# A change to a kernel

A Trainium2 kernel in Tile. Each change is traced through the code before it is run; then its result is given, and at the end why.

## The inputs

From the reference program:

~~~python
D_MODEL = 1024
BATCH = 1
SEQ = 512
DEPTH = 2
CHUNK = 64
N_META = 16
Q_BLOCK = 128
PAD = Q_BLOCK - N_META
N_A_LAYERS = DEPTH // 2
N_B_LAYERS = DEPTH - N_A_LAYERS
RMS_EPS = 1e-6
GN_EPS = 1e-5
ROPE_THETA = 10000.0
MASK_VALUE = -1e30
RET_HEADS = 4
RET_QK_DIM = D_MODEL // RET_HEADS
RET_V_DIM = 2 * D_MODEL // RET_HEADS
RET_IN = 2 * RET_HEADS * RET_QK_DIM + 2 * RET_HEADS * RET_V_DIM
MLA_HEADS = 8
MLA_NOPE = 128
MLA_ROPE = 64
MLA_V = 128
MLA_Q_RANK = 768
MLA_KV_RANK = 512
FFN_HIDDEN = ((8 * D_MODEL + 3 * 256 - 1) // (3 * 256)) * 256
kernel_name = "yoco_retention_mla_meta_chunk_causal_trunk"
_drawn_inputs = setup_inputs
def setup_inputs(seed: int = 0) -> dict:
    key = jax.random.key(seed)
    ks = jax.random.split(key, 24)
    f32 = jnp.float32
    res = (2 * DEPTH) ** -0.5
    def w(k, shape, fan_in, scale=1.0):
        return jax.random.normal(k, shape, f32) * (fan_in ** -0.5) * scale
    def gain(k, shape):
        return 1.0 + 0.02 * jax.random.normal(k, shape, f32)
    return {
        "x": jax.random.normal(ks[0], (BATCH, SEQ, D_MODEL), f32),
        "meta": jax.random.normal(ks[1], (N_META, D_MODEL), f32),
        "norm_mix_g": gain(ks[2], (DEPTH, D_MODEL)),
        "norm_ffn_g": gain(ks[3], (DEPTH, D_MODEL)),
        "ret_w_in": w(ks[4], (N_A_LAYERS, D_MODEL, RET_IN), D_MODEL),
        "ret_gn_g": gain(ks[5], (N_A_LAYERS, RET_HEADS * RET_V_DIM)),
        "ret_w_o": w(ks[6], (N_A_LAYERS, RET_HEADS * RET_V_DIM, D_MODEL), RET_HEADS * RET_V_DIM, res),
        "mla_norm_kv_g": gain(ks[7], (D_MODEL,)),
        "mla_w_kv_a": w(ks[8], (D_MODEL, MLA_KV_RANK + MLA_ROPE), D_MODEL),
        "mla_kv_a_norm_g": gain(ks[9], (MLA_KV_RANK,)),
        "mla_w_kv_b": w(ks[10], (MLA_KV_RANK, MLA_HEADS * (MLA_NOPE + MLA_V)), MLA_KV_RANK),
        "mla_w_q_a": w(ks[11], (N_B_LAYERS, D_MODEL, MLA_Q_RANK), D_MODEL),
        "mla_q_a_norm_g": gain(ks[12], (N_B_LAYERS, MLA_Q_RANK)),
        "mla_w_q_b": w(ks[13], (N_B_LAYERS, MLA_Q_RANK, MLA_HEADS * (MLA_NOPE + MLA_ROPE)), MLA_Q_RANK),
        "mla_w_o": w(ks[14], (N_B_LAYERS, MLA_HEADS * MLA_V, D_MODEL), MLA_HEADS * MLA_V, res),
        "ffn_w1": w(ks[15], (DEPTH, D_MODEL, FFN_HIDDEN), D_MODEL),
        "ffn_w3": w(ks[16], (DEPTH, D_MODEL, FFN_HIDDEN), D_MODEL),
        "ffn_w2": w(ks[17], (DEPTH, FFN_HIDDEN, D_MODEL), FFN_HIDDEN, res),
        "final_g": gain(ks[18], (D_MODEL,)),
    }
def setup_inputs(seed=0):
    import zlib
    import numpy as np
    out = dict(_drawn_inputs(seed))
    spreads = {}
    factors = {'norm_mix_g': 4.311,
     'norm_ffn_g': 5.255,
     'ret_gn_g': 8.0,
     'mla_norm_kv_g': 8.0,
     'mla_kv_a_norm_g': 8.0,
     'mla_q_a_norm_g': 8.0,
     'final_g': 2.907}
    for name, (base, spread) in spreads.items():
        noise = np.random.default_rng([zlib.crc32(name.encode()), seed]).standard_normal(out[name].shape)
        drawn = base * np.exp(spread * noise) if base else spread * noise
        out[name] = __import__('jax').numpy.asarray(drawn.astype(out[name].dtype))
    for name, factor in factors.items():
        out[name] = (out[name] * factor).astype(out[name].dtype)
    return out
~~~

## The kernel

This version passes the check below. Parts that the changes do not touch are left out, as marked.

~~~python
from contextlib import ExitStack
from functools import partial
import numpy as np
import concourse.bacc as bacc
import concourse.bass as bass
import concourse.tile as tile
from concourse import mybir
from concourse.bass_utils import run_bass_kernel_spmd
F32 = mybir.dt.float32
F32R = mybir.dt.float32r
BF16 = mybir.dt.bfloat16
AF = mybir.ActivationFunctionType
ALU = mybir.AluOpType
AX = mybir.AxisListType
PSUM = bass.MemoryType.PSUM
P = 128
D = 1024
KD = D // P
SEQ = 512
META = 16
T = SEQ + META
HT = T // 2
CHUNK = 64
RH = 4
RDV = 512
MH = 8
NOPE = 128
ROPE = 64
QRANK = 768
KVRANK = 512
HID = 2816
KH = HID // P
XOFF = 144
TW = XOFF + SEQ
RMS_EPS = 1e-6
GN_EPS = 1e-5
MASK = -1e30
WC = 1024
RING = 3
EW = 4 * HT
RET_SLOTS = 45
MLA_SLOTS = 45
PARTS = (3, 3, 2, 3)
Q1, Q2, Q3, Q7, Q6, Q5, Q4 = range(7)
GAINS = {"mix0": (0, 8), "ffn0": (8, 8), "kv": (16, 8), "mix1": (24, 8), "ffn1": (32, 8),
         "final": (40, 8), "kva": (48, 4), "qa": (52, 6), "gn": (58, 16)}
NG = 74
FILL = ((0, 0, 2, 1, 2), (2, 0, 2, 0, 1), (1, 0, 2, 2, 1), (1, 0, 1, 1, 2),
        (0, 1, 1, 1, 2), (1, 1, 1, 1, 2), (0, 1, 2, 2, 2), (0, 1, 0, 2, 2))
def drain(steps):
    for _ in steps:
        pass
class Filler:
    def __init__(self, work):
        self.work = work
    def step(self):
        while self.work:
            first = next(iter(self.work))
            try:
                return next(self.work[first])
            except StopIteration:
                del self.work[first]
    def steps(self, n):
        for _ in range(n):
            self.step()
    def until(self, name):
        while name in self.work:
            first = next(iter(self.work))
            drain(self.work.pop(first))
class Head:
    def __init__(self, k, n, kn, v, vi, qn, qr, krh, krl):
        self.k, self.nc, self.n = k, k.nc, n
        self.kn, self.v, self.vi, self.qn, self.qr, self.krh, self.krl = kn, v, vi, qn, qr, krh, krl
        self.p = [None] * 4
        self.pm = k.meta_p[n % 2]
    def scores(self, i):
# ... lines 77 to 81 left out
        ps = self.k.ps()
        spans = [(0, max(nk, 256))] if nk <= 512 else [(0, HT), (HT, HT)]
        for b, (c0, w) in enumerate(spans):
            out = ps[:, b * 512 : b * 512 + w]
            cs = slice(c0, c0 + w)
            terms = [(qn[0], kn[0]), (qn[0], kn[1]), (qn[1], kn[0]), (self.qr, self.krh), (self.qr, self.krl)]
            m0 = nk - CHUNK - c0
            masked = 0 <= m0 < w
            for t, (x, y) in enumerate(terms):
                nc.tensor.matmul(out, x[:, qs], y[:, cs], start=t == 0, stop=t == 4 and not masked)
            if masked:
                nc.tensor.matmul(ps[:, b * 512 + m0 : b * 512 + m0 + CHUNK], self.k.ma, self.k.mb,
                                 start=False, stop=True)
        one = len(spans) == 1
        sv = ps[:, :nk] if one else self.k.halves(ps)
        p = self.p[i] = self.k.temp()
        pv = p[:, :nk] if one else self.k.two(p)
        mx = self.k.small.tile([P, 4], F32, tag="mx", name=self.k.name("mx"))
# ... lines 100 to 104 left out
    def weights(self, i):
        k, nc, p = self.k, self.nc, self.p[i]
        qs = slice(i * P, (i + 1) * P)
        if i == 0:
            self.ph, self.pl = ([k.wide(F32R)[:, : 2 * SEQ].rearrange("p (j q) -> p j q", j=2) for _ in range(2)]
                                for _ in range(2))
            for z in (self.ph, self.pl):
                nc.vector.memset(z[1].bitcast(F32)[:, 1, 256:384], 0.0)
        pt = k.ps()
        for j in range(i + 1):
            nc.tensor.transpose(pt[:, j * P : (j + 1) * P], p[:, META + j * P : META + (j + 1) * P], k.ident)
        nc.tensor.transpose(pt[:META, 512 : 512 + P], p[:, :META], k.ident)
        ptv = pt[:, : (i + 1) * P].rearrange("p (j q) -> p j q", q=P)
        for j in range(0, i + 1, 2):
            js = slice(0, min(2, i + 1 - j))
            k.split(self.ph[j // 2][:, js, qs], self.pl[j // 2][:, js, qs], ptv[:, j : min(j + 2, i + 1)])
        k.stacked(self.pm[:, qs], pt[:META, 512 : 512 + P], 64)
    def values(self):
        k, nc = self.k, self.nc
        po = k.ps()
        c = slice(self.vi * P, (self.vi + 1) * P)
        for j in range(4):
            vh, vl = (u[:, c] for u in self.v[j])
            q0 = min(j, 2) * P
            ph, pl = (z[j // 2][:, j % 2, q0:] for z in (self.ph, self.pl))
            for t, (x, y) in enumerate(((vh, ph), (vh, pl), (vl, ph))):
                nc.tensor.matmul(po[:, q0:SEQ], x, y, start=j == 0 and t == 0, stop=False)
        nc.tensor.matmul(po[:, :SEQ], self.v[4][:, c], self.pm[:, :SEQ], start=False, stop=True)
        pool = k.yp if self.n >= 2 else None
        hi, lo = k.slot(F32R, pool), k.slot(F32R, pool)
        k.split(hi[:, :SEQ], lo[:, :SEQ], po[:, :SEQ])
        return hi, lo
class Quad:
    def __init__(self, k, src, size):
        self.k, self.src, self.n, self.f = k, src, size * P, {}
    def part(self, j):
        return self.src[:, j * self.n : (j + 1) * self.n]
    def mid(self, c11, c12):
        pass
    def act(self):
        pass
    def fin(self, c2):
        pass
class Up(Quad):
    def __init__(self, k, src, size, m, x, hid, w):
        super().__init__(k, src, size)
        self.m, self.x, self.hid, self.w = m, x, hid, w
    def xs(self):
        return self.x
    def two(self, z):
        return z[:, : 2 * self.w].rearrange("p (h c) -> p h c", h=2)
    def mid(self, c11, c12):
        self.t = self.k.temp()
        for i, c in enumerate((c11, c12)):
            cs = slice(i * self.w, (i + 1) * self.w)
            self.k.tt(self.t[:, cs], c, self.k.r[:, cs], ALU.mult)
    def act(self):
        t = self.t[:, : 2 * self.w]
        self.k.nc.scalar.activation(out=t, in_=t, func=AF.Silu)
    def fin(self, c2):
        k, n = self.k, 2 * self.w
        u = self.k.temp()
        k.tt(self.two(u), c2, self.two(self.t), ALU.mult)
        if self.m % 2 == 0:
            k.vv = k.wide()[:, : 2 * n].rearrange("p (i c) -> p i c", i=2)
        k.tt(k.vv[:, self.m % 2], u[:, :n], k.acc[:, :n], ALU.mult)
        if self.m % 2:
            self.hid.append(k.vv)
class Down(Quad):
    def __init__(self, k, src, size, o, ops, first, done, full):
        super().__init__(k, src, size)
        self.o, self.ops, self.first, self.done, self.full = o, ops, first, done, full
    def xs(self):
        return [self.ops[j] for j in range(self.first, self.first + self.n // P)]
    def h(self, i):
        z = self.k.h[2 * self.o + i]
        return (z if self.full else z[:, META:]).rearrange("p (h c) -> p h c", h=2)
    def squares(self, i):
        if self.done and not self.full:
            m = 2 * self.o + i
            self.k.square_add(self.k.acc[:, :SEQ], self.k.h[m][:, META:], m == 0)
    def mid(self, c11, c12):
        h = self.h(0)
        self.k.tt(h[:, 0], c11, h[:, 0], ALU.add)
        self.k.tt(h[:, 1], c12, h[:, 1], ALU.add)
        self.squares(0)
    def fin(self, c2):
        h = self.h(1)
        self.k.tt(h, h, c2, ALU.subtract)
        self.squares(1)
class Kernel:
    def __init__(self, ctx, tc, a):
        self.tc, self.nc, self.a = tc, tc.nc, a
        nc = self.nc
        self.cp = ctx.enter_context(tc.tile_pool(name="const", bufs=1))
        self.small = ctx.enter_context(tc.tile_pool(name="small", bufs=6))
        self.tp = ctx.enter_context(tc.tile_pool(name="temps", bufs=4))
        self.open = {}
        self.n = 0
    def name(self, s):
        self.n += 1
        return f"{s}_{self.n}"
    def pool(self, name, side="left", bufs=1, space=None):
        kw = {"space": space} if space else {}
        self.n += 1
        c = self.tc.tile_pool(name=f"{name}{self.n}", bufs=bufs, side=side, reuse_waits="tile", **kw)
        self.open[name] = c
        return c.__enter__()
    def shut(self, *names):
        for n in names:
            self.open.pop(n).__exit__(None, None, None)
    def slot(self, dtype=F32, pool=None):
        return (pool or self.sp).tile([P, T], dtype, tag="slot", name=self.name("s"))
    def temp(self):
        return self.tp.tile([P, T], F32, tag="tmp", name=self.name("t"))
    def wide(self, dtype=F32):
        return self.tp.tile([P, EW], dtype, tag="wide", name=self.name("e"))
    def bank(self):
        return self.pp.tile([P, 512], F32, tag="bk", name=self.name("bk"))
    def ps(self):
        return self.pp.tile([P, 1024], F32, tag="ps", name=self.name("ps"))
    def const(self, shape, dtype=F32, name=None, src=None, eng=None):
        t = self.cp.tile(shape, dtype, tag=name, name=name)
        if src is not None:
            (eng or self.nc.gpsimd).dma_start(out=t, in_=src)
        return t
    @staticmethod
    def halves(ps):
        return ps.rearrange("p (h c) -> p h c", h=2)[:, :, :HT]
    @staticmethod
    def two(x):
        return x.rearrange("p (h c) -> p h c", h=2)
    def view(self, ps, full):
        return self.halves(ps) if full else ps[:, :SEQ]
    def cols(self, x, full):
        return self.two(x[:, :T]) if full else x[:, :SEQ]
    def tt(self, out, a, b, op):
        self.nc.vector.tensor_tensor(out=out, in0=a, in1=b, op=op)
    def split(self, hi, lo, src):
        self.nc.scalar.copy(out=hi, in_=src)
        self.tt(lo, src, hi.bitcast(F32), ALU.subtract)
    def stacked(self, dst, src, lo_at):
        hi_at = 96 - lo_at
        self.nc.scalar.copy(out=dst[:META], in_=src)
        self.tt(dst[lo_at : lo_at + META], src, dst[:META].bitcast(F32), ALU.subtract)
        self.nc.scalar.copy(out=dst[hi_at : hi_at + META], in_=src)
    def split_scaled(self, hi, lo, src, scale):
        self.nc.scalar.activation(out=hi, in_=src, func=AF.Copy, scale=scale)
        self.nc.vector.scalar_tensor_tensor(
            out=lo, in0=src, scalar=scale, in1=hi.bitcast(F32), op0=ALU.mult, op1=ALU.subtract)
    def raw(self):
        return self.wp.tile([P, WC], F32, tag="raw", name=self.name("raw"))
    def ring(self):
        return [self.wp.tile([P, WC], F32R, tag=t, name=self.name(t)) for t in ("whi", "wlo")]
    def weights(self, src, n=WC):
        raw, hi, lo = (z[:, :n] for z in (self.raw(), *self.ring()))
        self.nc.sync.dma_start(out=raw, in_=src)
        self.split(hi, lo, raw)
        return hi, lo
    def mm(self, ps, w, x, first, last, full):
        mm = self.nc.tensor.matmul
        for i, (p, q) in enumerate(((0, 0), (0, 1), (1, 0))):
            s, e = first and i == 0, last and i == 2
            if full:
                for h in range(2):
                    mm(ps[:, h * 512 : h * 512 + HT], w[p], x[q][:, h * HT : (h + 1) * HT], start=s, stop=e)
            else:
                mm(ps[:, :SEQ], w[p], x[q], start=s, stop=e)
    def gemm(self, src, m0, nm, x, full, chunk_k=8, evac=None, mid=None, mid_at=0, ready=()):
        nk = len(x)
        for m in range(m0, m0 + nm):
            ps = self.ps()
            for k0 in range(0, nk, chunk_k):
                k1 = min(nk, k0 + chunk_k)
                if ready:
                    hi, lo = ready.pop(0)
                else:
                    hi, lo = self.weights(src[m][:, k0 * P : k1 * P], (k1 - k0) * P)
                for k in range(k0, k1):
                    c = slice((k - k0) * P, (k - k0 + 1) * P)
                    self.mm(ps, (hi[:, c], lo[:, c]), self.pair(x[k], full), k == 0, k == nk - 1, full)
            if mid and m == m0 + mid_at:
                mid()
            evac(m, ps)
            yield
    def pair(self, x, full):
        n = T if full else SEQ
        return x[0][:, :n], x[1][:, :n]
    def square_add(self, acc, x, first):
        if first:
            self.nc.scalar.activation(out=acc, in_=x, func=AF.Square)
        else:
            t = self.temp()
            tv = t[:, : acc.shape[-1]]
            self.nc.scalar.activation(out=tv, in_=x, func=AF.Square)
            self.tt(acc, acc, tv, ALU.add)
    def parted(self, acc, full):
        n = T if full else SEQ
        hi, lo = self.slot(F32R), self.slot(F32R)
        self.split(hi[:, :n], lo[:, :n], acc[:, :n])
        return hi, lo
    def colsum(self, acc, full):
        ps = self.ps()
        n, w = (T, HT) if full else (SEQ, SEQ)
        one, acc = (self.ones_r, acc) if isinstance(acc, tuple) else (self.ones, (acc,))
        for i, z in enumerate(acc):
            for h in range(n // w):
                self.nc.tensor.matmul(ps[:, h * 512 : h * 512 + w], one, z[:, h * w : (h + 1) * w],
                                      start=i == 0, stop=i == len(acc) - 1)
        return ps
    def rstd(self, r, acc, n, eps, full):
        self.root(r, self.colsum(acc, full), n, eps, full)
    def root(self, r, ps, n, eps, full):
        rv = self.cols(r, full)
        self.nc.scalar.activation(out=rv, in_=self.view(ps, full), func=AF.Sqrt, scale=1.0 / n, bias=eps)
        w = T if full else SEQ
        self.nc.vector.reciprocal(out=r[:, :w], in_=r[:, :w])
    def g(self, name, i):
        o = GAINS[name][0] + i
        return self.gains[:, o : o + 1]
    def run(self):
        nc, a = self.nc, self.a
        self.h = [self.const([P, T], name=f"h{k}") for k in range(KD)]
        self.gains = self.const([P, P], name="gains", src=a["gains"], eng=nc.sync)
        self.ones = self.const([P, P], name="ones")
        nc.vector.memset(self.ones, 1.0)
        self.ones_r = self.const([P, P], F32R, name="ones_r")
        nc.vector.memset(self.ones_r.bitcast(F32), 1.0)
        self.eps_rms = self.const([P, 1], name="eps_rms")
        nc.vector.memset(self.eps_rms, RMS_EPS)
        self.eps_gn = self.const([P, 1], name="eps_gn")
        nc.vector.memset(self.eps_gn, GN_EPS)
        self.acc = self.const([P, T], name="acc")
        self.r = self.const([P, T], name="r")
        self.wp = self.pool("wp", bufs=RING)
        self.yp = self.pool("yp", "right", 8)
        self.metas("rm", KD)
        self.pp = self.pool("pp", bufs=4, space=PSUM)
        self.sp = self.pool("sp", bufs=RET_SLOTS)
        self.retention()
        self.shut("pp", "yp")
        self.ffn(0, True)
        self.yp = self.pool("yp", "right", 8)
        self.metas("mm", 4)
        self.pp = self.pool("pp", bufs=4, space=PSUM)
        self.sp = self.pool("sp", bufs=MLA_SLOTS)
        self.mla()
        self.shut("pp", "yp")
        self.ffn(1, False)
        self.shut("wp")
    def metas(self, name, n):
        pool = self.pool(name)
        make = lambda t, shape: pool.tile(shape, F32R, tag=t, name=self.name(t))
        self.meta_v = [make(f"meta_v{i}", [80, RDV]) for i in range(2)]
        self.meta_p = [make(f"meta_p{i}", [80, T]) for i in range(2)]
        self.xm = make("xm", [P, n, 48])
        for z in self.meta_v + self.meta_p + [self.xm]:
            self.nc.vector.memset(z.bitcast(F32), 0.0)
    def prep(self, k, name, full, pool=None):
        v = self.h[k] if full else self.h[k][:, META:]
        n = T if full else SEQ
        hi, lo = self.slot(F32R, pool), self.slot(F32R, pool)
        self.split_scaled(hi[:, :n], lo[:, :n], v, self.g(name, k))
        return hi, lo
    def prep_ffn(self, layer, k):
        full = layer == 0
        n = T if full else SEQ
        v = self.h[k] if full else self.h[k][:, META:]
        if k == 0:
            self.x = []
        if k % 2 == 0:
            self.vv = self.wide()[:, : 2 * n].rearrange("p (i c) -> p i c", i=2)
        self.nc.scalar.activation(out=self.vv[:, k % 2], in_=v, func=AF.Copy, scale=self.g(f"ffn{layer}", k))
        self.square_add(self.acc[:, :n], v, k == 0)
        if k % 2:
            self.x.extend(self.operands(self.xp, self.vv, n // 2))
    def retention(self):
# ... lines 382 to 384 left out
        for i in range(3):
            z = [self.raw(), *self.ring()]
            w.append([[t[:, h * 512 : (h + 1) * 512] for t in z] for h in range(2)])
        (nc.gpsimd).dma_start(out=self.h[0], in_=a["xT"][:, 0])
        for z, y in zip(w, src):
            nc.sync.dma_start(out=z[0][0], in_=y[:, 0:512])
        (nc.gpsimd).dma_start(out=self.h[1], in_=a["xT"][:, 1])
        (nc.gpsimd).dma_start(out=self.h[2], in_=a["xT"][:, 2])
        (nc.gpsimd).dma_start(out=self.h[3], in_=a["xT"][:, 3])
        for z, y in zip(w, src):
            nc.sync.dma_start(out=z[1][0], in_=y[:, 512:1024])
        (nc.gpsimd).dma_start(out=self.h[4], in_=a["xT"][:, 4])
        (nc.gpsimd).dma_start(out=self.h[5], in_=a["xT"][:, 5])
        (nc.gpsimd).dma_start(out=self.h[6], in_=a["xT"][:, 6])
        (nc.gpsimd).dma_start(out=self.h[7], in_=a["xT"][:, 7])
        pk, pq = [self.ps(), self.ps()], [self.ps()]
        x = []
        acc = self.slot()
        for k in range(KD):
            c = slice(k % 4 * P, (k % 4 + 1) * P)
            x.append(self.prep(k, "mix0", True))
            for ps, z in zip(pk + pq, w):
                raw, hi, lo = z[k // 4]
                self.split(hi[:, c], lo[:, c], raw[:, c])
                self.mm(ps, (hi[:, c], lo[:, c]), x[k], k == 0, k == KD - 1, True)
            self.square_add(acc, self.h[k], k == 0)
        ct, st = self.slot(), self.slot()
        nc.gpsimd.dma_start(out=ct, in_=a["trig"][:, 0])
        nc.gpsimd.dma_start(out=st, in_=a["trig"][:, 1])
        drain(self.gemm(a["w_q"], 1, 1, x, True, evac=lambda m, ps: pq.append(ps)))
        k, q = self.rotate(pk, ct, st), self.rotate(pq, ct, st)
        values = self.ret_values(0, x)
        next(values)
        self.meta_tiles(x)
        r = self.slot()
        ps = self.colsum(acc, True)
        rc = self.const([P, 5], name="rc")
        pc = ps[:, HT : HT + 5]
        for j in range(5):
            lo, n = (16 + P * j, P) if j < 4 else (0, META)
            nc.tensor.matmul(pc[:n, j : j + 1], acc[:, lo : lo + n], self.ones[:, 0:1], start=True, stop=True)
        nc.vector.memset(rc, 1.0)
        for lo, hi, n in ((0, 4, P), (4, 5, META)):
# ... lines 428 to 430 left out
        self.root(r, ps, D, self.eps_rms[:, 0:1], True)
        project = None
        for hd in range(RH):
            dec = self.wide()[:, :TW]
            nc.gpsimd.dma_start(out=dec, in_=a["decay"][hd])
            decm = self.wide()[:META, :T]
            nc.gpsimd.dma_start(out=decm, in_=a["decay_meta"][hd])
            if hd:
                pk, pq = [], []
                drain(self.gemm(a["w_k"], 2 * hd, 2, x, True, evac=lambda m, ps: pk.append(ps)))
                next(project)
                k = self.rotate(pk, ct, st)
                k = [self.parted(z, True) for z in k]
                drain(project)
                drain(self.gemm(a["w_q"], 2 * hd, 2, x, True, evac=lambda m, ps: pq.append(ps)))
                values = self.ret_values(hd, x)
                next(values)
# ... lines 448 to 454 left out
            sc = self.ret_scores(q, k, dec, decm, rc, self.meta_p[hd % 2])
            drain(values)
            o = self.ret_out(sc, v)
            gate = []
            def silu_gate(m, ps):
                t = self.temp()
                self.tt(self.two(t), self.halves(ps), self.two(r), ALU.mult)
                s = self.slot()
                nc.scalar.activation(out=s, in_=t, func=AF.Silu)
                gate.append(s)
            gates = self.gemm(a["w_g"], 4 * hd, 4, x, True, evac=silu_gate)
            y = []
            for _ in self.group_norm(hd, o, gate, y):
                next(gates, None)
            drain(gates)
            project = self.ret_project(hd, y)
        self.shut("sp", "rm")
        self.wx = self.pool("wx")
        self.xp = self.pool("xp", bufs=4)
        drain(project)
    def rotate(self, got, c, s):
        p1, p2 = (self.halves(p) for p in got)
        out = []
        for u, w, op in ((c, s, ALU.subtract), (s, c, ALU.add)):
            m1, m2 = self.slot(), self.temp()
            self.tt(self.two(m1), p1, self.two(u), ALU.mult)
            self.tt(self.two(m2), p2, self.two(w), ALU.mult)
            self.tt(m1, m1, m2, op)
            out.append(m1)
        return out
    def meta_tiles(self, x):
        for k, z in enumerate(x):
            for i in range(2):
                self.nc.scalar.copy(out=self.xm[:, k, 32 * i : 32 * i + META], in_=z[i].bitcast(F32)[:, :META])
    def token_rows(self, x, xm, w, j, out):
        mm = self.nc.tensor.matmul
        ps = self.ps()
        last = len(x) - 1
        if j < 4:
            c = slice(META + P * j, META + P * (j + 1))
            for k in range(last + 1):
                for i, (p, q) in enumerate(((0, 0), (0, 1), (1, 0))):
                    mm(ps[:, :256], x[k][p][:, c], w[k][q], start=k == 0 and i == 0, stop=k == last and i == 2)
            self.split(*out, ps[:, :256])
            return
        for k in range(last + 1):
            for i in (1, 0) if k else (0, 1):
                if i == 0:
                    mm(ps[:48, :256], xm[:, k], w[k][0], start=k == 0, stop=k == last)
                else:
                    mm(ps[:META, :256], xm[:, k, :META], w[k][1], start=False, stop=False)
        t = self.temp()[:META, :256]
        self.nc.scalar.copy(out=t, in_=ps[32:48, :256])
        self.tt(t, ps[:META, :256], t, ALU.add)
# ... lines 509 to 625 left out
    def operands(self, pool, vv, w):
        xp = pool.tile([P, 7, 2, HT], F32R, tag="xp", name=self.name("xp"))
# ... lines 628 to 638 left out
    def quads(self, seq, w, start, hidden):
# ... lines 640 to 642 left out
        def load1(q):
            q.r1 = f3(q, self.raw())
            nc.sync.dma_start(out=q.r1, in_=q.src[:, : 2 * q.n].rearrange("p (j c) -> p j c", j=2))
        def load3(q):
            q.r3 = f3(q, self.wx.tile([P, WC], F32, tag="raw3", name=self.name("raw3"), bufs=2))
            nc.sync.dma_start(out=q.r3[:, 0], in_=q.part(1))
        def load2(q):
            q.r2 = f3(q, self.raw())
            nc.sync.dma_start(out=q.r2[:, 1], in_=q.part(2))
        def load4(q):
            q.r4 = self.wx.tile([P, WC // 2], F32, tag="raw4", name=self.name("raw4"))[:, : q.n]
            nc.sync.dma_start(out=q.r4, in_=q.part(3))
        def add1(q):
            nc.gpsimd.dma_start(out=q.r1[:, 1], in_=q.part(3), accum_op=ALU.add)
        def add3(q):
            nc.gpsimd.dma_start(out=q.r3[:, 0], in_=q.part(0), accum_op=ALU.add)
        def sum2(q):
            nc.vector.scalar_tensor_tensor(out=q.r2[:, 0], in0=q.r1[:, 0], scalar=-1.0, in1=q.r1[:, 1],
                                           op0=ALU.mult, op1=ALU.subtract)
        def sum4(q):
            self.tt(q.r3[:, 1], q.r2[:, 1], q.r2[:, 0], ALU.subtract)
        def group(q, raw, *names):
            hi, lo = (f3(q, z) for z in self.ring())
            self.split(hi, lo, raw)
            for j, p in enumerate(names):
                q.f[p] = hi[:, j], lo[:, j]
        def group4(q):
            hi, lo = (self.wx.tile([P, WC // 2], F32R, tag=t, name=self.name(t))[:, : q.n] for t in ("whi4", "wlo4"))
            self.split(hi, lo, q.r4)
            q.f[Q4] = hi, lo
        def product(q, bank, p, first):
            wt = q.f[p]
            for k, xp in enumerate(q.xs()):
                cs = slice(k * P, (k + 1) * P)
                for i, (u, v) in enumerate(((0, 0), (0, 1), (1, 0))):
                    nc.tensor.matmul(bank, wt[u][:, cs], xp[:, p, v, :w], start=first and k == 0 and i == 0,
                                     stop=False, skip_group_check=True)
        def begin():
            a, b = seq[:2]
# ... lines 682 to 691 left out
            sum2(a)
            group(a, a.r1, Q1, Q5)
            load2(b)
            sum4(a)
        def combine(q):
            self.tt(q.ps[:, 0::2], q.ps[:, 0:2], q.q5[:, None, :].to_broadcast([P, 2, w]), ALU.add)
        def period(i):
            q, nxt, far = (seq[j] if j < len(seq) else None for j in range(i, i + 3))
# ... lines 700 to 708 left out
            if prev:
# ... lines 710 to 712 left out
                hidden(i)
                product(prev, prev.d, Q7, False)
                product(prev, prev.b, Q3, False)
                combine(prev)
                prev.mid(prev.a, prev.b)
            if nxt:
                sum2(nxt)
            if q:
# ... lines 721 to 727 left out
                if i == 0:
                    start()
                q.q5 = self.temp()[:, :w]
                nc.scalar.copy(out=q.q5, in_=q.c)
            if nxt:
                group(nxt, nxt.r1, Q1, Q5)
                if far:
                    load2(far)
            if q:
                product(q, q.a, Q2, False)
                product(q, q.b, Q6, False)
                nc.scalar.copy(out=q.d, in_=q.b)
            if prev:
                prev.act()
                product(prev, prev.d, Q4, False)
                prev.fin(prev.ps[:, 1:3])
            if far:
# ... lines 745 to 750 left out
        for j, ins in enumerate(bb.instructions):
            if j >= n0 and ins.engine in behind:
                self.tc.add_manual_dep(ins, behind[ins.engine], mybir.DependencyInfo(
                    mybir.DependencyClass.NoSync, mybir.DependencyReason.DATA), reason="order")
            behind[ins.engine] = ins.name
    def ffn(self, layer, full):
        nc, a = self.nc, self.a
        pool = self.pool("bk", bufs=1, space=PSUM)
        self.banks = [(pool.tile([P, 512], F32, tag=f"a{i}", name=f"a{i}_{layer}"),
                       pool.tile([P, 3, 512], F32, tag=f"b{i}", name=f"b{i}_{layer}")) for i in range(2)]
        w = HT if full else SEQ // 2
        n = 2 * w
        for _, z in self.banks:
            for j in (0, 1):
                nc.tensor.matmul(z[:, j, :w], self.ones_r, self.x[0][:, 0, 0, :w], start=True, stop=False,
                                 skip_group_check=True)
        self.hp = self.pool("hp", "right", 3)
        x, r, acc = self.x, self.r, self.acc[:, :n]
        two = lambda z: z[:, :n].rearrange("p (h c) -> p h c", h=2)
        def root(bank):
            for h in range(2):
                c = slice(h * w, (h + 1) * w)
                nc.tensor.matmul(bank[:, :w], self.ones, acc[:, c], start=True, stop=True)
                nc.scalar.activation(out=r[:, c], in_=bank[:, :w], func=AF.Sqrt, scale=1.0 / D, bias=self.eps_rms[:, 0:1])
            nc.vector.reciprocal(out=r[:, :n], in_=r[:, :n])
        def start():
            root(self.banks[1][0])
            nc.scalar.activation(out=acc, in_=r[:, :n], func=AF.Copy, scale=-1.0)
        hid, ops, seq, room = [], [], [], []
        m = 0
        for part, size in enumerate(PARTS):
            end = min(2 * sum(PARTS[: part + 1]) + 2, KH) if part < 2 else KH
            while m < end:
                seq.append(Up(self, a[f"w13_{layer}"][m], KD // 2, m, x, hid, w))
                m += 1
            if part == 2:
                room += [(self.xp, len(seq) + 1)] * 2
            for o in range(KD // 2):
                seq.append(Down(self, a[f"w2_{layer}_{part}"][o], size, o, ops, sum(PARTS[:part]), part == 3, full))
            if part < 2:
                room += [(self.hp, len(seq) + 1)] * 3
        room = [(self.hp, 0)] * 3 + room
        rest = []
        def hidden(i):
            if rest:
                drain(rest.pop())
            elif len(ops) < len(hid) and i >= room[len(ops)][1]:
                rest.append(self.operands(room[len(ops)][0], hid[len(ops)], w))
                ops.append(next(rest[0]))
        self.quads(seq, w, start, hidden)
        self.shut("hp", "xp", "wx")
        if not full:
            root(self.banks[0][0])
            for k in range(KD):
                hv = self.h[k][:, META:]
                nc.vector.scalar_tensor_tensor(out=hv, in0=hv, scalar=self.g("final", k), in1=r[:, :n],
                                               op0=ALU.mult, op1=ALU.mult)
                nc.sync.dma_start(out=a["outT"][:, k], in_=hv)
        self.shut("bk")
    def mla(self):
        nc, a = self.nc, self.a
        first = [self.weights(a["w_kva"][0])]
        xkv = [self.prep(k, "kv", True) for k in range(KD)]
        xq = []
        for k in range(KD):
            self.square_add(self.acc, self.h[k], k == 0)
        acc = self.parted(self.acc, True)
        r = self.r
        ktr = self.slot()
        nc.gpsimd.dma_start(out=ktr, in_=a["ktrig"])
        qtr = [self.slot(), self.slot()]
        for i in range(2):
            nc.gpsimd.dma_start(out=qtr[i][:, :SEQ], in_=a["qtrig"][:, i])
        self.ident = self.const([P, P], name="ident", src=a["ident"])
        self.ma = self.const([P, P], BF16, name="ma")
        nc.vector.memset(self.ma, 0.0)
        nc.vector.memset(self.ma[0:1, 0:CHUNK], 1.0)
        self.mb = self.const([P, CHUNK], BF16, name="mb")
        nc.vector.memset(self.mb, 0.0)
        nc.vector.memset(self.mb[0:1, :], MASK)
        craw, qraw = [], []
        kacc, qacc = self.slot(), self.slot()
        def evac_kv(m, ps):
            t = self.slot()
            self.tt(self.two(t), self.halves(ps), self.two(r), ALU.mult)
            craw.append(t)
            if m < 4:
                self.square_add(kacc, t, m == 0)
        def evac_q(m, ps):
            z = self.slot()
            self.tt(z[:, :SEQ], ps[:, :SEQ], r[:, META:], ALU.mult)
            qraw.append(z)
            self.square_add(qacc[:, :SEQ], z[:, :SEQ], m == 0)
        for m, _ in enumerate(self.gemm(a["w_kva"], 0, 5, xkv, True, evac=evac_kv, ready=first,
                                        mid=partial(self.rstd, r, acc, D, self.eps_rms[:, 0:1], True))):
            for k in range(2 * m, min(2 * m + 2, KD)):
                xq.append(self.prep(k, "mix1", False, self.yp if k < 4 else None))
        ckv, cq = [], []
        norm = self.normed(craw, kacc, "kva", KVRANK, True, ckv)
        steps = self.gemm(a["w_qa"], 0, QRANK // P, xq, False, evac=evac_q)
        next(steps)
        kr = craw.pop()
        next(norm)
        next(steps)
        t, u = self.temp(), self.temp()
        self.tt(t[0:ROPE], kr[0:ROPE], ktr[0:ROPE], ALU.mult)
        self.tt(u[0:ROPE], kr[ROPE:P], ktr[ROPE:P], ALU.mult)
        self.tt(t[0:ROPE], t[0:ROPE], u[0:ROPE], ALU.add)
        krh, krl = self.slot(F32R), self.slot(F32R)
        self.split(krh[0:ROPE], krl[0:ROPE], t[0:ROPE])
        for z in (krh, krl):
            nc.gpsimd.dma_start(out=z[ROPE:P], in_=z[0:ROPE])
        for _ in steps:
            next(norm, None)
        drain(norm)
        self.meta_tiles(ckv)
        kv = [None] * (MH // 2)
        qn = [None] * MH
        qrope, att = [None, None], []
        def keys_values(pr):
            kn = []
            whi, wlo = self.weights(a["w_kbk"][pr])
            for i in range(2):
                ps = self.ps()
                for k in range(4):
                    c = slice((i * 4 + k) * P, (i * 4 + k + 1) * P)
                    self.mm(ps, (whi[:, c], wlo[:, c]), ckv[k], k == 0, k == 3, True)
                hi, lo = (self.slot(F32R, None if pr else self.yp) for _ in range(2))
                self.split(self.two(hi), self.two(lo), self.halves(ps))
                kn.append((hi, lo))
                yield
            v = []
            kv[pr] = kn, v
            yield from self.mla_values(pr, ckv, v)
        def query(n):
            def evac(m, ps):
                hi, lo = self.slot(F32R), self.slot(F32R)
                self.split(hi[:, :SEQ], lo[:, :SEQ], ps[:, :SEQ])
                qn[n] = hi, lo
            yield from self.gemm(a["w_qbn"], n, 1, cq, False, evac=evac)
        def rotary(g):
            got = []
            steps = self.gemm(a["w_qbr"], 2 * g, 2, cq, False, evac=lambda m, ps: got.append(ps[:, :SEQ]))
            yield next(steps)
            next(steps)
            qrope[g] = [self.slot(F32R) for _ in range(4)]
            yield from self.rotate_queries(got, qtr, qrope[g])
        def project(pairs, g):
            while len(att) <= 2 * pairs[-1] + 1:
                yield
            w = [self.weights(a["w_mo"][pr, g]) for pr in pairs]
            for m in range(4 * g, 4 * g + 4):
                ps = self.ps()
                for i, pr in enumerate(pairs):
                    for k in range(2):
                        c = slice((m % 4 * 2 + k) * P, (m % 4 * 2 + k + 1) * P)
                        self.mm(ps, (w[i][0][:, c], w[i][1][:, c]), self.pair(att[2 * pr + k], False),
                                i == 0 and k == 0, i == len(pairs) - 1 and k == 1, False)
                hv = self.h[m][:, META:]
                self.tt(hv, ps[:, :SEQ], hv, ALU.add)
                if 3 in pairs:
                    self.prep_ffn(1, m)
                yield
        first, second = keys_values(0), keys_values(1)
        next(first)
        norm = self.normed(qraw, qacc, "qa", QRANK, False, cq)
        next(norm)
        drain(first)
        for i, _ in enumerate(norm):
            if i % 2:
                next(second)
        drain(rotary(0))
        drain(second)
        drain(query(0))
        drain(query(1))
        order = {"q2": query(2), "q3": query(3), "p0": project([0], 0), "p0b": project([0], 1), "kv2": keys_values(2),
                 "r1": rotary(1), "q4": query(4), "q5": query(5), "kv3": keys_values(3), "q6": query(6),
                 "q7": query(7), "p1": project([1], 0), "p1b": project([1], 1), "p2": project([2], 0)}
        filler = Filler(order)
        prev = None
        for n in range(MH):
            pr, i = divmod(n, 2)
            filler.until(f"q{n}")
            kn, v = kv[pr]
            cur = Head(self, n, kn[i], v, i, qn[n], qrope[n // 4][n % 4], krh, krl)
            cur.scores(0)
            filler.steps(FILL[n][0])
            if prev:
                prev.weights(3)
            filler.steps(FILL[n][1])
            cur.scores(1)
            filler.steps(FILL[n][2])
            if prev:
                att.append(prev.values())
            cur.scores(2)
            cur.weights(0)
            filler.steps(FILL[n][3])
            cur.scores(3)
            cur.weights(1)
            filler.steps(FILL[n][4])
            cur.weights(2)
            prev = cur
        prev.weights(3)
        filler.step()
        att.append(prev.values())
        filler.until("p2")
        self.shut("sp", "mm")
        self.wx = self.pool("wx")
        self.xp = self.pool("xp", bufs=4)
        drain(project([3], 0))
        drain(project([2, 3], 1))
    def normed(self, raw, acc, name, n, full, out):
        w = T if full else SEQ
        r = self.slot()
        self.rstd(r, acc, n, self.eps_rms[:, 0:1], full)
        yield
        for k, z in enumerate(raw):
            self.nc.vector.scalar_tensor_tensor(out=z[:, :w], in0=z[:, :w], scalar=self.g(name, k), in1=r[:, :w],
                                                op0=ALU.mult, op1=ALU.mult)
            hi, lo = self.slot(F32R), self.slot(F32R)
            self.split(hi[:, :w], lo[:, :w], z[:, :w])
            out.append((hi, lo))
            yield
    def mla_values(self, pr, ckv, out):
        w = self.weights(self.a["w_kbv"][pr])
        w = [[u[:, k * 256 : (k + 1) * 256] for u in w] for k in range(4)]
        pool = None if pr else self.yp
        v = [(self.slot(F32R, pool), self.slot(F32R, pool)) for _ in range(2)]
        for j in range(5):
            if j < 4:
                c = (j % 2) * 256
                out.append([u[:, c : c + 256] for u in v[j // 2]])
            else:
                out.append(self.meta_v[pr // 2][:, pr % 2 * 256 : (pr % 2 + 1) * 256])
            self.token_rows(ckv, self.xm, w, j, out[j])
            yield
    def rotate_queries(self, got, tr, heads):
        p1, p2 = got
        c, s = (z[:, :SEQ] for z in tr)
        parts = []
        for u, w, op in ((c, s, ALU.subtract), (s, c, ALU.add)):
            m1, m2 = self.slot()[:, :SEQ], self.slot()[:, :SEQ]
            self.tt(m1, p1, u, ALU.mult)
            self.tt(m2, p2, w, ALU.mult)
            parts.append((m1, m2, op))
        for half, (m1, m2, op) in enumerate(parts):
            self.tt(m1, m1, m2, op)
            hi, lo = (self.slot(F32R)[:, :SEQ] for _ in range(2))
            self.split(hi, lo, m1)
            for j in range(4):
                to, of = half * 32, slice(32 * j, 32 * j + 32)
                self.nc.scalar.copy(out=heads[j][to : to + 32, :SEQ], in_=m1[of])
                self.nc.gpsimd.dma_start(out=heads[j][64 + to : 96 + to, :SEQ], in_=lo[of])
                if j % 2:
                    yield
def _blocks(w, cols=P):
    k, m = w.shape
    return np.ascontiguousarray(
        w.reshape(k // P, P, m // cols, cols).transpose(2, 1, 0, 3)).reshape(m // cols, P, k // P * cols)
def _pair(w1, w2):
    half = [z.reshape(-1, 2, P, P).transpose(1, 2, 0, 3).reshape(2, P, -1) for z in (w1, w2)]
    return np.ascontiguousarray(np.concatenate([half[0][0], half[1][0], half[0][1], half[1][1]], 1))
def _angles(dim):
    inv = np.float32(1.0) / (np.float32(10000.0) ** (np.arange(0, dim, 2, dtype=np.float32) / np.float32(dim)))
    ang = np.arange(T, dtype=np.float32)[None, :] * inv.astype(np.float32)[:, None]
    return np.cos(ang).astype(np.float32), np.sin(ang).astype(np.float32)
def _constants():
    c, s = _angles(256)
    trig = np.stack([c, s], 1)
    c, s = _angles(ROPE)
    ktrig = np.concatenate([c, c, -s, s], 0)
    qtrig = np.stack([np.tile(c[:, META:], (4, 1)), np.tile(s[:, META:], (4, 1))], 1)
# ... lines 1023 to 1030 left out
    f = lambda z: np.ascontiguousarray(z, dtype=np.float32)
    return {"trig": f(trig), "ktrig": f(ktrig), "qtrig": f(qtrig), "decay": f(decay),
            "decay_meta": f(decay_meta), "ident": np.eye(P, dtype=np.float32)}
def _arrays(i):
# ... lines 1035 to 1047 left out
    for n in range(2):
# ... lines 1049 to 1051 left out
        k = 0
        for part, size in enumerate(PARTS):
            rows = w2[k : k + 2 * size * P]
            k += 2 * size * P
            a[f"w2_{n}_{part}"] = np.stack([_pair(cols(rows, m), cols(rows, m + 1)) for m in range(0, KD, 2)])
    wk = i["mla_w_kv_a"]
    r1, r2 = wk[:, KVRANK : KVRANK + 32], wk[:, KVRANK + 32 :]
    a["w_kva"] = _blocks(np.concatenate([wk[:, :KVRANK], r1, r2, r2, r1], 1))
    kb = i["mla_w_kv_b"].reshape(KVRANK, MH, 2, NOPE)
    kk = kb[:, :, 0].reshape(4, P, 4, 2, NOPE).transpose(2, 1, 3, 0, 4)
# ... lines 1062 to 1071 left out
def kernel(**inputs):
    arrays = _arrays(inputs)
    nc = bacc.Bacc("TRN2", target_bir_lowering=False, num_devices=1)
    a = {k: nc.dram_tensor(k, v.shape, mybir.dt.from_np(v.dtype), kind="ExternalInput").ap()
         for k, v in arrays.items()}
    a["outT"] = nc.dram_tensor("outT", (P, KD, SEQ), F32, kind="ExternalOutput").ap()
    with tile.TileContext(nc) as tc:
        with ExitStack() as ctx:
            Kernel(ctx, tc, a).run()
    r = run_bass_kernel_spmd(nc, [arrays], core_ids=[0])
    out = np.asarray(r.results[0]["outT"]).transpose(1, 0, 2).reshape(D, SEQ)
    return np.ascontiguousarray(out.T)[None]
~~~

## The check

Each version is built for the chip and then run in the instruction-level simulator with its race detector on. The run must end, and the outputs must be finite and agree with the reference within bounds. A version can fail by a data race, a semaphore race, a deadlock, NaN or inf, wrong values, a read of memory that it has not written, or a refusal by the build. The simulator fills memory that was never written with NaN and refuses most reads of bytes that still belong to an earlier tile. Tile gives a tile its slot at its first write; tiles of one tag take their slots in the order in which the code first writes them, while other ready work may be reordered; a deadlock over slots is found when the kernel is built. The race detector takes semaphore waits and drains, with what follows from them, as order. Queue order serves between TensorE's matmuls and transposes, except in the row-tile case below; on another engine it does not order a compute instruction's write after an earlier compute instruction's read, whatever the distance. It also counts as data races, when nothing orders them, two engines on one PSUM bank and 32-partition quadrant, reads included; two matmuls from different row tiles of one tiling mode into one bank and quadrant; and two Pool instructions in which different Q7 cores both read or both write the same 16 partitions, the cores being counted from each operand's start partition. A wait on an engine's compute instruction covers its earlier compute instructions. Most reads of SBUF or PSUM bytes last written under another tensor's name are refused, padding included.

## Change 1, to the kernel above

~~~diff
--- before.py
+++ after.py
@@ -39,7 +39,7 @@
 RING = 3
 EW = 4 * HT
 RET_SLOTS = 45
-MLA_SLOTS = 45
+MLA_SLOTS = 49
 PARTS = (3, 3, 2, 3)
 Q1, Q2, Q3, Q7, Q6, Q5, Q4 = range(7)
 GAINS = {"mix0": (0, 8), "ffn0": (8, 8), "kv": (16, 8), "mix1": (24, 8), "ffn1": (32, 8),
@@ -130,7 +130,7 @@
             for t, (x, y) in enumerate(((vh, ph), (vh, pl), (vl, ph))):
                 nc.tensor.matmul(po[:, q0:SEQ], x, y, start=j == 0 and t == 0, stop=False)
         nc.tensor.matmul(po[:, :SEQ], self.v[4][:, c], self.pm[:, :SEQ], start=False, stop=True)
-        pool = k.yp if self.n >= 2 else None
+        pool = k.yp if self.n >= 6 else None
         hi, lo = k.slot(F32R, pool), k.slot(F32R, pool)
         k.split(hi[:, :SEQ], lo[:, :SEQ], po[:, :SEQ])
         return hi, lo
@@ -344,7 +344,7 @@
         self.retention()
         self.shut("pp", "yp")
         self.ffn(0, True)
-        self.yp = self.pool("yp", "right", 8)
+        self.yp = self.pool("yp", "right", 4)
         self.metas("mm", 4)
         self.pp = self.pool("pp", bufs=4, space=PSUM)
         self.sp = self.pool("sp", bufs=MLA_SLOTS)
@@ -816,9 +816,9 @@
             self.square_add(self.acc, self.h[k], k == 0)
         acc = self.parted(self.acc, True)
         r = self.r
-        ktr = self.slot()
+        ktr = self.slot(pool=self.yp)
         nc.gpsimd.dma_start(out=ktr, in_=a["ktrig"])
-        qtr = [self.slot(), self.slot()]
+        qtr = [self.slot(pool=self.yp), self.slot(pool=self.yp)]
         for i in range(2):
             nc.gpsimd.dma_start(out=qtr[i][:, :SEQ], in_=a["qtrig"][:, i])
         self.ident = self.const([P, P], name="ident", src=a["ident"])
@@ -829,7 +829,7 @@
         nc.vector.memset(self.mb, 0.0)
         nc.vector.memset(self.mb[0:1, :], MASK)
         craw, qraw = [], []
-        kacc, qacc = self.slot(), self.slot()
+        kacc, qacc = self.slot(pool=self.yp), self.slot()
         def evac_kv(m, ps):
             t = self.slot()
             self.tt(self.two(t), self.halves(ps), self.two(r), ALU.mult)
@@ -844,7 +844,7 @@
         for m, _ in enumerate(self.gemm(a["w_kva"], 0, 5, xkv, True, evac=evac_kv, ready=first,
                                         mid=partial(self.rstd, r, acc, D, self.eps_rms[:, 0:1], True))):
             for k in range(2 * m, min(2 * m + 2, KD)):
-                xq.append(self.prep(k, "mix1", False, self.yp if k < 4 else None))
+                xq.append(self.prep(k, "mix1", False))
         ckv, cq = [], []
         norm = self.normed(craw, kacc, "kva", KVRANK, True, ckv)
         steps = self.gemm(a["w_qa"], 0, QRANK // P, xq, False, evac=evac_q)
@@ -875,7 +875,7 @@
                 for k in range(4):
                     c = slice((i * 4 + k) * P, (i * 4 + k + 1) * P)
                     self.mm(ps, (whi[:, c], wlo[:, c]), ckv[k], k == 0, k == 3, True)
-                hi, lo = (self.slot(F32R, None if pr else self.yp) for _ in range(2))
+                hi, lo = self.slot(F32R), self.slot(F32R)
                 self.split(self.two(hi), self.two(lo), self.halves(ps))
                 kn.append((hi, lo))
                 yield
@@ -923,9 +923,7 @@
         drain(second)
         drain(query(0))
         drain(query(1))
-        order = {"q2": query(2), "q3": query(3), "p0": project([0], 0), "p0b": project([0], 1), "kv2": keys_values(2),
-                 "r1": rotary(1), "q4": query(4), "q5": query(5), "kv3": keys_values(3), "q6": query(6),
-                 "q7": query(7), "p1": project([1], 0), "p1b": project([1], 1), "p2": project([2], 0)}
+        order = {"q2": query(2), "q3": query(3), "r1": rotary(1), "kv2": keys_values(2), "p0": project([0], 0), "p0b": project([0], 1), "q4": query(4), "q5": query(5), "kv3": keys_values(3), "q6": query(6), "q7": query(7), "p1": project([1], 0), "p1b": project([1], 1), "p2": project([2], 0), "p2b": project([2], 1)}
         filler = Filler(order)
         prev = None
         for n in range(MH):
@@ -953,12 +951,12 @@
         prev.weights(3)
         filler.step()
         att.append(prev.values())
-        filler.until("p2")
+        filler.until("p2b")
         self.shut("sp", "mm")
         self.wx = self.pool("wx")
         self.xp = self.pool("xp", bufs=4)
         drain(project([3], 0))
-        drain(project([2, 3], 1))
+        drain(project([3], 1))
     def normed(self, raw, acc, name, n, full, out):
         w = T if full else SEQ
         r = self.slot()
@@ -974,8 +972,7 @@
     def mla_values(self, pr, ckv, out):
         w = self.weights(self.a["w_kbv"][pr])
         w = [[u[:, k * 256 : (k + 1) * 256] for u in w] for k in range(4)]
-        pool = None if pr else self.yp
-        v = [(self.slot(F32R, pool), self.slot(F32R, pool)) for _ in range(2)]
+        v = [(self.slot(F32R), self.slot(F32R)) for _ in range(2)]
         for j in range(5):
             if j < 4:
                 c = (j % 2) * 256
~~~

### Trace

1. Hunks in order.
- `MLA_SLOTS` 45 to 49: size of `sp`, tag `slot`, 2112 B per slot.
- `Head.values`: only heads 6 and 7 take `yp`; heads 0 to 5 take `sp`.
- `yp` 8 to 4 slots.
- `ktr`, `qtr`, `kacc` move from `sp` to `yp`.
- `xq` 0 to 3 move from `yp` to `sp`.
- `kn` of pair 0 moves to `sp`.
- `order`: `r1` and `kv2` now come before `p0`, and `p2b` is added.
- The tail: `until("p2b")`, then `project([3], 1)`.
- `mla_values`: `v` of pair 0 moves to `sp`.

2. Space. 45 + 8 = 53 slots before and 49 + 4 = 53 after, so the bytes are equal. It closes there.

3. `yp` with 4 slots. First writes are `ktr`, `qtr[0]`, `qtr[1]` (DMA) and `kacc` (evac_kv m=0): four. Next come hi and lo of heads 6 and 7, four more. `ktr` ends at the `kr` rotation, `kacc` at `next(norm)`, and `qtr` at rotary(1). The fill steps finish `r1` in head 1, before head 6. This closes.

4. The tail. Is an `att` tile read after its pool closes? `until("p2b")` drains p1, p1b, p2 and p2b before `self.shut("sp", "mm")`; after it `project([3], g)` reads only `att[6]` and `att[7]`, in `yp`, which is still open. Each `h[m]` gets pairs 0 to 3 once, and `prep_ffn(1, m)` runs for m 0 to 7. `until("q4")` drains the rest of p0b with `att` already at length 3, so no endless Python loop. Values are kept.

5. `sp` counts before the head loop. xkv 16 and acc 2 make 18; by m=3 xkv 16, craw 4, xq 16 make 36, and 37 at m=4. Then xkv is free. Through w_qa the total stays below 40. Afterwards ckv 8, krh/krl 2, cq 12, pair 0 (kn 4, v 4), and three steps of `second` (6) make 36. rotary(0) adds m1, m2 twice (40), then hi, lo and four heads, with m2 and hi dying: 44 at most. After `drain(second)`: 8+2+12+8+8+4 = 42. query(0) and query(1): 46.

6. Head 0, `FILL[0]` = (0, 0, 2, 1, 2). The two steps after scores(1) run q2 (48) and q3 (50). The lo of q3 is the fiftieth of 49. Is that already a deadlock? `scores(3)` of head 0 is the last reader of `qn[0]` (2), `kn[0]` (2) and `qrope[0][0]` (1). It needs no `sp` slot. The `ps` order is q3, s2, w0, r1a, s3, with 4 buffers; q3 and r1a are held, s2 and w0 come free, so s3 can run ahead. Five slots come free and q3's lo is written: 45 live. Reordering closes this one.

7. `r1`. Steps r1b and r1c follow, in `rotate_queries`. m1, m2, m1', m2' bring 49; m2 dies (48); hi 49; lo is again the fiftieth. The in-place add of the second half frees m2' and lets lo in; at the second head of qrope[1] the slots are full again, and the release that helps then is scores(3) of head 1. The two rotary `ps` tiles are already read by the four products. In head 1 the `ps` order is s0, w3, s1, kv2a, kv2b, val0, s2, w0, s3: kv2a, kv2b and val0 are held for slots, and s2, w0, s3 pass one after another through the fourth. So head 1's five slots come free, and rotary(1) ends with 44 live: ckv 8, kr 2, cq 12, v of pair 0 4, pair 1 8, qrope[0] heads 2 and 3 2, qn 2 and 3 4, qrope[1] 4. This closes also, narrowly.

8. `kv2` and head 0's values. `FILL[1]` = (2, 0, 2, 0, 1): the first two steps end rotary(1) (its yields are r1a and four more), the next two are kv2a and kv2b, each a `kn` pair: 46, 48. Then `att.append(prev.values())` for head 0 asks `sp` for hi (49) and lo (50). `pool = k.yp if self.n >= 6 else None` is what puts them there.

9. What can release a slot now? v of pair 0 (4 slots) is read by head 1's `values()`, at n=2. pair 1, qrope[0][2] and qn[2] wait for head 2, whose scores(3) is at n=2. ckv waits for kv2 and kv3, cq for q7, kr for all heads. qrope[1], the new `kn` and `att[0]` are read later still; `p0`, the reader of `att[0]`, stands after `kv2`. So the earliest release is val1 or head 2's scores(3).

10. Can either run ahead of val0's lo? `ps` tiles of one tag are first written in code order.
- val0's `ps` is held: `k.split(hi[:, :SEQ], lo[:, :SEQ], po[:, :SEQ])` cannot write lo.
- kv2c's is held: `self.split(*out, ps[:, :256])` needs the first write of v[0], behind val0's lo.
- kv2d's is held: it writes the same v[0].
- kv2e's is held: it needs v[1].
That is 4 of `bufs=4`. kv2f gets none, and val1 and head 2's scores(3) come behind it. val0's lo waits for val1, val1 for a `ps`, and the `ps` for val0's lo: a cycle.

11. Check of the count that decides by one slot: 2 (kr) + 8 (ckv) + 12 (cq) + 4 (v of pair 0) + 8 (pair 1) + 2 (qrope[0]) + 4 (qn) + 4 (qrope[1]) + 4 (kn of pair 2) + 2 (att[0]) = 50, against 49. Unlike steps 6 and 7, no reader that could release runs without a fifth `ps`. In the old order p0 stood before kv2 and r1, and its idle yields used up the fill steps while `len(att)` was below 2; pair 0 and `att[2]` onward also lived in `yp`.

12. Left-out lines: scores lacks its head and tail, which cannot plausibly release ckv, cq or `v`; token_rows prints the j<4 path in full.

13. Forecast: operands, values and pool lifetimes hold, and no new access lacks order. The slot cycle of steps 8 to 10 is met on every schedule that keeps first writes in code order, so the build should report a deadlock over slots before anything runs.

Verdict before the run: it deadlocks (chance of passing: 6 in 100).

### Result

The version deadlocked.

~~~text
DeadlockException: Deadlock detected!
Tile whi_1628_11792 (needed by I-11795, InstTensorCopy from kernel.py::244) is waiting for a slot of tag 'whi' of pool 'wp1' (bufs=3); all of that tag's slots are held by whi_1553_11364, whi_1585_11548, whi_1615_11713.
Tile raw_1669_12027 (needed by I-12030, InstDMACopy from kernel.py::261) is waiting for a slot of tag 'raw' of pool 'wp1' (bufs=3); all of that tag's slots are held by raw_1627_11791, raw_1637_11847, raw_1645_11889.
Tile e_1578_11519 (needed by I-11522, InstMemset from kernel.py::112) is waiting for a slot of tag 'wide' of pool 'temps' (bufs=4); all of that tag's slots are held by e_1543_11321, e_1544_11322, e_1545_11323, e_1546_11324.
Tile s_1539_11304 (needed by I-11306, InstTensorTensor from kernel.py::242) is waiting for a slot of tag 'slot' of pool 'sp1255' (bufs=49); all of that tag's slots are held by s_1346_10285, s_1347_10286, s_1354_10328, s_1355_10329, s_1362_10369, s_1363_10370, s_1370_10410, s_1371_10411, s_1378_10451, s_1379_10452, s_1394_10538, s_1395_10539, s_1396_10540, s_1397_10541, s_1404_10618, s_1405_10619, s_1406_10623, s_1407_10624, s_1412_10658, s_1413_10659, s_1414_10663, s_1415_10664, s_1416_10668, s_1417_10669, s_1419_10697, s_1420_10698, s_1421_10702, s_1422_10703, s_1423_10707, s_1424_10708, s_14 [cut]
Tile ps_1570_11471 (needed by I-11472, InstMatmult from kernel.py::497) is waiting for a slot of tag 'ps' of pool 'pp1254' (bufs=4); all of that tag's slots are held by ps_1537_11289, ps_1559_11373, ps_1564_11414, ps_1569_11456.
If the tiles on a line above must be live at the same time, raise bufs= for their tag or give some of them another tag.
  line 1075, in kernel: with tile.TileContext(nc) as tc:
~~~

## Trying a fix

Step 10 found this cycle: `s_1539` is val0's lo in the 49-slot `sp`, `ps_1537` its held product; `ps_1559`, `ps_1564`, `ps_1569` are kv2c to kv2e, waiting `ps_1570` kv2f. Sparing val0's two slots leaves pair 2's `v` short, so `kv2` must follow `p0b`.

~~~diff
--- before.py
+++ after.py
@@ -924,5 +924,5 @@
         drain(query(0))
         drain(query(1))
-        order = {"q2": query(2), "q3": query(3), "r1": rotary(1), "kv2": keys_values(2), "p0": project([0], 0), "p0b": project([0], 1), "q4": query(4), "q5": query(5), "kv3": keys_values(3), "q6": query(6), "q7": query(7), "p1": project([1], 0), "p1b": project([1], 1), "p2": project([2], 0), "p2b": project([2], 1)}
+        order = {"q2": query(2), "q3": query(3), "r1": rotary(1), "p0": project([0], 0), "p0b": project([0], 1), "kv2": keys_values(2), "q4": query(4), "q5": query(5), "kv3": keys_values(3), "q6": query(6), "q7": query(7), "p1": project([1], 0), "p1b": project([1], 1), "p2": project([2], 0), "p2b": project([2], 1)}
         filler = Filler(order)
         prev = None
~~~

After `r1`, 44 slots are live; val0 makes 46, and pair 0's `v` frees four before val1 takes two. `p0` idles until `att` holds two. When `until("q4")` drains `kv2`, 32 are live, so it ends at 40. `q4`, `q5` and kv3a peak at 46 of 49, and pair 1's `v` frees four before val3 takes two. The narrow passages of steps 6 and 7 remain, with fewer held `ps`; a later fault hidden by the deadlock is the main risk. Chance of passing: 85 in 100.

The patched version passed the check.

The run confirms that the slot cycle is gone and that no second fault followed; it does not confirm the forecast's counts one by one, and no chip ran it. It cures the fault for the check, giving up `kv2` ahead of `p0`; `r1` stays there. "`kv2` must follow `p0b`" is too strong: it is enough that its held tiles stay behind val1. `kv2` between `p0` and `p0b` would meet that, untested. "Fewer held `ps`" is true of step 7's passage alone; in step 6's, q3 and r1a are held as before.

## Why change 1 failed

The deciding rule is in the check's text: first writes of one tag keep code order, so a reader that would release slots cannot take a `ps` tile while earlier ones held for those slots fill all four buffers. Before the change, `p0` idled until `att` held two entries, which kept `kv2` behind head 1's `values()`, and pair 0's kn and v lay in `yp`.

On a chip. The build stops while the instructions are being ordered, so no program exists and nothing reaches a chip.

The trace in hindsight. The forecast was right, and by the reported cause: steps 8 to 11 decided it and hold. The result settles the doubts of steps 6 and 7, since the build got past q3's lo and `rotary(1)`.

Step 12 rested on the left-out parts of `scores` ("cannot plausibly release"), a guess that the message bears out. Steps 3 and 4, on `yp` reuse and the tail, could not be tested by the failing build; the patched version keeps those lines and passed.

The trace named no second fault, and none showed. Step 11 sets the case one slot over, but one more slot would not have been enough: the v slots of `kv2` are asked for before head 1's `values()` as well.

To carry over. When a change moves tiles between slot pools or reorders filler work, count the live slots of the tag at each first write, and then check whether the next releasing reader can get its PSUM tile past the earlier tiles that are held waiting for those slots.
